# A change to a kernel

A Trainium2 kernel in raw Bass. Each change is traced through the code before it is run; then its result is given, and at the end why.

## The inputs

From the reference program:

~~~python
D_MODEL = 1024
BATCH = 1
SEQ = 512
DEPTH = 2
DEC_BATCH = 8
DEC_SEQ = 4
PAST_LEN = 4096
PAGE_SIZE = 128
N_MIXERS = 2
N_GLA = (DEPTH + 1) // 2
N_HGRN = DEPTH // 2
CHUNK = 64
GLA_HEADS = 4
GLA_KEY_DIM = D_MODEL // 2
GLA_VAL_DIM = D_MODEL
GLA_DK = GLA_KEY_DIM // GLA_HEADS
GLA_DV = GLA_VAL_DIM // GLA_HEADS
GLA_GATE_RANK = 16
GLA_GATE_NORM = 16.0
HGRN_EXPAND = 128
HGRN_HEADS = D_MODEL // HGRN_EXPAND
HGRN_F_DIM = D_MODEL
HGRN_I_DIM = D_MODEL
HGRN_DF = HGRN_F_DIM // HGRN_HEADS
HGRN_DI = HGRN_I_DIM // HGRN_HEADS
D_FF = 2816
PLE_DIM = 256
RMS_EPS = 1e-6
kernel_name = 'hybrid_gla_hgrn2_macaron_step'
_drawn_inputs = setup_inputs
def setup_inputs(seed: int = 0) -> dict:
    key = jax.random.key(seed)
    ks = iter(jax.random.split(key, 40))
    nrm = lambda shape, scale: jax.random.normal(next(ks), shape, jnp.float32) * scale
    gain = lambda shape: 1.0 + nrm(shape, 0.02)
    D = D_MODEL
    gla_in_w = 2 * GLA_KEY_DIM + 2 * GLA_VAL_DIM + GLA_GATE_RANK
    hgrn_in_w = 2 * HGRN_F_DIM + 2 * HGRN_I_DIM
    return {
        'x_prompt': nrm((BATCH, SEQ, D), 1.0),
        'x_sample': nrm((DEC_BATCH, DEC_SEQ, D), 1.0),
        'state_gla': nrm((N_GLA, DEC_BATCH, GLA_HEADS, GLA_DK, GLA_DV), 0.5),
        'state_hgrn': nrm((N_HGRN, DEC_BATCH, HGRN_HEADS, HGRN_DF, HGRN_DI), 0.5),
        'p_prompt': nrm((DEPTH, BATCH, SEQ, PLE_DIM), 1.0),
        'p_sample': nrm((DEPTH, DEC_BATCH, DEC_SEQ, PLE_DIM), 1.0),
        'ffn1_norm': gain((DEPTH, D)),
        'ffn1_w_gu': nrm((DEPTH, D, 2 * D_FF), D ** -0.5),
        'ffn1_w_down': nrm((DEPTH, D_FF, D), D_FF ** -0.5),
        'mix_norm': gain((DEPTH, D)),
        'gla_w_in': nrm((N_GLA, D, gla_in_w), D ** -0.5),
        'gla_w_gk_up': nrm((N_GLA, GLA_GATE_RANK, GLA_KEY_DIM), GLA_GATE_RANK ** -0.5),
        'gla_b_gk': nrm((N_GLA, GLA_KEY_DIM), 0.1),
        'gla_gn': gain((N_GLA, GLA_DV)),
        'gla_w_out': nrm((N_GLA, GLA_VAL_DIM, D), GLA_VAL_DIM ** -0.5),
        'hgrn_w_in': nrm((N_HGRN, D, hgrn_in_w), D ** -0.5),
        'hgrn_gn': gain((N_HGRN, HGRN_DI)),
        'hgrn_w_out': nrm((N_HGRN, HGRN_I_DIM, D), HGRN_I_DIM ** -0.5),
        'hgrn_lower_bounds': nrm((DEPTH, HGRN_F_DIM), 0.1),
        'ffn2_norm': gain((DEPTH, D)),
        'ffn2_w_gu': nrm((DEPTH, D, 2 * D_FF), D ** -0.5),
        'ffn2_w_down': nrm((DEPTH, D_FF, D), D_FF ** -0.5),
        'ple_norm': gain((DEPTH, D)),
        'ple_w_gate': nrm((DEPTH, D, D), D ** -0.5),
        'ple_w_proj': nrm((DEPTH, PLE_DIM, D), PLE_DIM ** -0.5),
        'final_norm': gain((D,)),
    }
def setup_inputs(seed=0):
    import zlib
    import numpy as np
    out = dict(_drawn_inputs(seed))
    spreads = {}
    factors = {'ffn1_norm': 3.729,
     'gla_gn': 15.034,
     'hgrn_gn': 57.296,
     'ffn2_norm': 6.566,
     'ple_norm': 64.0,
     'final_norm': 7.773}
    for name, (base, spread) in spreads.items():
        noise = np.random.default_rng([zlib.crc32(name.encode()), seed]).standard_normal(out[name].shape)
        drawn = base * np.exp(spread * noise) if base else spread * noise
        out[name] = __import__('jax').numpy.asarray(drawn.astype(out[name].dtype))
    for name, factor in factors.items():
        out[name] = (out[name] * factor).astype(out[name].dtype)
    return out
~~~

## The kernel

This version passes the check below. Parts that the changes do not touch are left out, as marked.

~~~python
from contextlib import ExitStack
import concourse.bass as bass
from concourse import mybir
ALU = mybir.AluOpType
ACT = mybir.ActivationFunctionType
F32 = mybir.dt.float32
F32R = mybir.dt.float32r
U32 = mybir.dt.uint32
P = 128
D = 1024
KT_D = D // P
T_PROMPT = 512
N_SEQ, T_SEQ = 8, 4
T_SAMPLE = N_SEQ * T_SEQ
T = T_PROMPT + T_SAMPLE
HALF = T // 2
F_FF = 2816
NF = F_FF // P
PLE = 256
EPS = 1e-6
RING = 4
UNIT = 1024
ROW_GN = 9 * KT_D
ROW_BGK = ROW_GN + 3
ROW_LB = ROW_BGK + 4
VROWS = ROW_LB + 2 * KT_D
# ... lines 27 to 33 stand in the diff
NCH = T_PROMPT // CHUNK
LEVELS = 7
REP = P // T_SAMPLE
LASTTILE = T - P
SROW = P - T_SAMPLE
# ... lines 39 to 44 left out
START = {}
# ... lines 46 to 79 left out
        self.norm = 1 if self.gla else 5
# ... lines 81 to 104 left out
def _build(nc, a, o, ctx):
    def sb(name, shape, dt=F32, where=ctx):
        return where.enter_context(nc.sbuf_tensor(name, shape, dt))
    ps = ctx.enter_context(nc.psum_tensor("ps", [P, 8, 512], F32))
    psf = ps[:].rearrange("p b n -> p (b n)")
    H = sb("h_resid", [P, KT_D, T])
    UH = sb("u_high", [P, KT_D, T], F32R)
    UL = sb("u_low", [P, KT_D, T], F32R)
    RAW = sb("w_raw", [P, RING, UNIT])
    WH = sb("w_high", [P, RING, UNIT], F32R)
    WL = sb("w_low", [P, RING, UNIT], F32R)
# ... lines 116 to 124 left out
    rstd = sb("rstd", [P, T])
    rstdT = sb("rstd_tok", [P, 5])
    ssq = sb("ssq", [P, T])
    tG = sb("t_gate", [P, T])
    tU = sb("t_up", [P, T])
    DEC = sb("decay_chunk", [P, 4, NCH])
    DECS = sb("decay_seq", [P, 4, N_SEQ])
    with ExitStack() as region:
# ... lines 133 to 138 stand in the diff
        YT = sb("y_tok", [P, 5, D], F32, region)
    with ExitStack() as region:
# ... lines 141 to 146 left out
    with ExitStack() as region:
        OHB = sb("o_high_b", [P, 4, T], F32R, region)
    with ExitStack() as region:
        Q = sb("q", [P, 4 * T], F32, region)
        K = sb("k", [P, 4 * T], F32, region)
# ... lines 152 to 180 left out
    with ExitStack() as region:
# ... lines 182 to 184 left out
    ROWS = rstd[0:VROWS, 0:P]
    gains = vecs[:, 0:ROW_GN].rearrange("p (e m) -> p e m", m=KT_D)
    def gain_row(e):
        return 2 * (e % 4) + e // 4 if e < 8 else 8
    gn = vecs[:, ROW_GN:ROW_GN + 3]
    bgk = vecs[:, ROW_BGK:ROW_BGK + 4]
    lbr = vecs[:, ROW_LB:VROWS].rearrange("p (l m) -> p l m", m=KT_D)
# ... lines 192 to 197 stand in the diff
        "diag_mm diag_out sdiag_out slvl_out chunk_exp qin_made ksuf_made ksuf_exp kdec_made dec_made "
        "kd_turned kds_turned vec_turned vec_made kd_out u_mm s_made kmask_made us_mm snew_made o_mm os_mm "
# ... lines 200 to 203 left out
    raw_sem = [s["raw0"], s["raw1"], s["raw2"], s["raw3"]]
    def pair(b):
        return ps[:, b:b + 2, 0:HALF]
    def halves(ap):
        return ap.rearrange("p (a b) -> p a b", a=2)
    def tile_of(t3, m):
        if isinstance(m, int):
            return halves(t3[:, m, :])
        return t3[:, bass.ds(m, 1), :].rearrange("p o (a b) -> p (o a) b", a=2)
    def flat_of(t3, m):
        if isinstance(m, int):
            return t3[:, m, :]
        return t3[:, bass.ds(m, 1), :].rearrange("p o t -> p (o t)")
# ... lines 217 to 252 left out
    def sample_blocks(t, gr, L):
        v = samples(t, gr).rearrange("p (n l) -> p n l", l=2 * L)
        return v[:, :, 0:L], v[:, :, L:2 * L], v[:, :, L - 1:L].to_broadcast([P, gr.NH * 16 // L, L])
    def sample_compact(t, gr, L):
        return t[:, gr.NH * 2 * P:gr.NH * (2 * P + 16)].rearrange("p (n l) -> p n l", l=L)
# ... lines 258 to 271 stand in the diff
            v = w.rearrange("(k p) n -> p k n", p=P)
            return v[:, k0:k1, bass.ds(c0, n)]
# ... lines 274 to 294 stand in the diff
        def state_loads(gr):
            st = a["state_gla"] if gr.gla else a["state_hgrn"]
            for half in range(2):
                if half == 0:
                    sp.wait_ge(s["lvl_mm"], LEVELS * (gr.gi + 1))
                else:
                    sp.wait_ge(s["kdec_made"], gr.gi + 1)
                for h in range(gr.NH):
                    sp.dma_start(S0[:, 4 * half:4 * half + 4, h * gr.V:(h + 1) * gr.V],
                                 st[0, 4 * half:4 * half + 4, gr.h0 + h].rearrange("b k v -> k b v")).then_inc(s["s0_in"], 16)
        def store_states(gr):
            out_p = o["gla_p"] if gr.gla else o["hgrn_p"]
            out_s = o["gla_s"] if gr.gla else o["hgrn_s"]
            sp.wait_ge(s["s_made"], 4 * gr.gi + 4)
            sp.dma_start(out_p[0, 0, gr.h0:gr.h0 + gr.NH].rearrange("h k v -> k h v"),
                         ST[:, 3, :].rearrange("p (h v) -> p h v", h=gr.NH)).then_inc(s["out_state"], 16)
            for half in range(2):
                sp.wait_ge(s["snew_made"], N_SEQ * gr.gi + 4 * half + 4)
# ... lines 313 to 315 left out
        def mix_sources(gr):
            w = a["gla_w_in"][0] if gr.gla else a["hgrn_w_in"][0]
            q0 = gr.h0 * P
            k0 = (512 if gr.gla else 1024) + gr.h0 * P
# ... lines 320 to 368 left out
    def _(pe):
        def weights(slot, k, kind, m0=0, mw=P, kw=P):
            w = WH if kind == "h" else WL
            return w[:, slot, k * kw + m0:k * kw + m0 + mw]
        def unit_ready(n):
            pe.wait_ge(s["lo_made"], n + 1)
        def products(slot, nk, k0, kt_total, bank, xh, xl, m0=0, kw=P, before=None, w0=0, cut=HALF):
            for k in range(nk):
                kk = k0 + k
                if before is not None:
                    before(kk)
                for part, (wk, x) in enumerate((("h", xh), ("h", xl), ("l", xh))):
                    for hf, (t0, t1) in enumerate(((0, cut), (cut, T))):
                        mm = pe.matmul(ps[:, bank + hf, 0:t1 - t0], weights(slot, w0 + k, wk, m0, P, kw),
                                       x[:, kk - w0, t0:t1],
                                       start=(kk == 0 and part == 0), stop=(kk == kt_total - 1 and part == 2))
            return mm
        def wait_u(e):
            def before(kk):
                pe.wait_ge(s["u_done"], 8 * e + kk + 1)
            return before
        def norm(e, by_token=False):
            pe.wait_ge(s["ssq_added"], 8 * e + 8)
            pe.wait_ge(s["h_done"], 8 * e + 7)
            for hf in range(2):
                mm = pe.matmul(ps[:, 4 + hf, 0:HALF], ones[:, :], ssq[:, hf * HALF:(hf + 1) * HALF], start=True, stop=True)
            if by_token:
                for c in range(5):
                    t0 = c * P if c < 4 else LASTTILE
                    mm = pe.matmul(ps[:, 4, 300 + c:301 + c], ssq[:, t0:t0 + P], ones[:, 0:1], start=True, stop=True)
# ... lines 399 to 437 stand in the diff
                down_tile(1, m4, False)
        def feature_tile(gr, j, n):
            e = gr.norm
            b = gr.feat_bank(j)
            if j < 2 and gr.g == 0:
                pe.wait_ge(s["h_done"], 8 * e + 6)
            elif gr.g == 0 and j == 2:
                pe.wait_ge(s["h_done"], 8 * e + 8)
                pe.wait_ge(s["rstd_done"], e + 1)
                pe.wait_ge(s["feat_out"], gr.feat0 + j - 1)
            elif j == gr.nfeat:
# ... lines 449 to 469 left out
            products(n % RING, KT_D, 0, KT_D, b, UH, UL,
                     before=wait_u(e) if j == 0 and gr.g == 0 else None,
# ... lines 472 to 496 left out
        def values(gr, u, n):
            unit_ready(n)
            for c in range(5):
# ... lines 500 to 506 left out
                for k in range(2):
                    kk = 2 * u + k
# ... lines 509 to 659 left out
        def out_proj(l):
# ... lines 661 to 663 left out
            def first_half(m):
                def before(kk):
# ... lines 666 to 668 left out
            def second_half(m):
                def before(kk):
# ... lines 671 to 760 left out
        def turn_out(c, m):
            cols = P if c < 4 else T_SAMPLE
# ... lines 763 to 772 left out
        for c in range(5):
            cols = P if c < 4 else T_SAMPLE
            tokens = rstd[:, c // 2 * P:c // 2 * P + P] if c % 2 else ssq[:, c * P:c * P + cols]
            mm = pe.matmul(ps[0:cols, 6, c:c + 1], tokens, ones[:, 0:1], start=True, stop=True)
        mm.then_inc(s["norm_mm"], 1)
        for c in range(3, 5):
# ... lines 779 to 782 left out
            for m in range(KT_D):
                mm = turn_out(c, m)
# ... lines 785 to 799 stand in the diff
            act.activation((tG, tU)[m % 2][:, :], H[:, m, :], ACT.Square).then_inc(s["sq_done"], 1)
        def scaled_out(m):
            act.activation(YF[:, m, :], H[:, m, :], ACT.Copy, scale=gain_of(8, m)).then_inc(s["y_even"], 1)
            act.wait_ge(s["y_even"], m + 1)
            act.activation(odd_chunks(YF[:, m, :]), odd_chunks(H[:, m, :], -1), ACT.Copy, scale=gain_of(8, m))\
               .then_inc(s["y_made"], 1)
        def high_out(e, m):
            act.activation(UH[:, m, :], H[:, m, :], ACT.Copy, scale=gain_of(e, m)).then_inc(s["uh_done"], 1)
        def tile_out(e, m, mc):
            act.wait_ge(s["h_done"], m + (8 * e + 1))
            if not isinstance(m, int) or 8 * e + m >= 2:
                act.wait_ge(s["ssq_added"], m + (8 * e - 1))
            if not isinstance(m, int):
                act.wait_ge(s["pool_const"], 1)
            if e < 8:
                act.activation(flat_of(UH, m), flat_of(H, m), ACT.Copy,
                               scale=gain_of(e, m)).then_inc(s["uh_done"], 1)
            act.activation((tG, tU)[mc % 2][:, :], flat_of(H, m), ACT.Square).then_inc(s["sq_done"], 1)
        def gain_of(e, m):
            return gains[:, gain_row(e), m:m + 1] if isinstance(m, int) else \
                gains[:, gain_row(e), bass.ds(m, 1)]
        def norm(e, by_token=False):
            act.preload_act_table_set("natural_log_exp_and_others")
            act.wait_ge(s["norm_mm"], e + 1)
            if by_token:
                act.activation(rstdT[:, :], ps[:, 4, 300:305], ACT.Ln, bias=consts[:, 0:1], scale=1.0 / D).then_inc(s["ln_done"], 1)
            act.activation(halves(rstd[:, :]), pair(4), ACT.Ln, bias=consts[:, 0:1], scale=1.0 / D).then_inc(s["ln_done"], 1)
            done = e + 1 + (e > 0) + (e > 4)
            act.wait_ge(s["ln_done"], done)
            if by_token:
                act.activation(rstdT[:, :], rstdT[:, :], ACT.Exp, scale=-0.5)
# ... lines 831 to 860 stand in the diff
                ahead(n)
                if j == 0 and gr.g == 0:
                    norm(gr.norm, True)
# ... lines 864 to 892 left out
        def values_out(gr, tiles):
            act.wait_ge(s["mm_units"], gr.v_unit + 4)
            act.wait_ge(s["rstd_done"], gr.norm + 1)
            for c in tiles:
                if c < 4:
                    ins = act.activation(V[:, c, :], ps[:, V_BANKS[c], :], ACT.Copy, scale=rstdT[:, c:c + 1])
                else:
                    for j in range(REP):
                        ins = act.activation(V[32 * j:32 * j + 32, c, :], ps[SROW:P, V_BANKS[c], :], ACT.Copy,
                                             scale=rstdT[SROW:P, c:c + 1])
# ... lines 903 to 938 left out
        def gate_end(gr):
            k = gr.gi - 1
            ex = GX[:, :]
            kk = K[:, :]
# ... lines 943 to 1019 left out
        def ple(l):
            e, n = 4 * l + 3, START["ple", l]
            for i, m in enumerate(PLE_ORDER):
# ... lines 1023 to 1038 left out
                if m == KT_D - 1 and l == 0:
                    act.wait_ge(s["mm_units"], n + len(PLE_ORDER))
# ... lines 1041 to 1053 left out
        for src in [a[nm].rearrange("l (m p) -> (l m) p", p=P) for nm in ("ffn1_norm", "mix_norm", "ffn2_norm", "ple_norm")] + \
                [a["final_norm"].rearrange("(m p) -> m p", p=P)] + \
                [a[nm].rearrange("l (m p) -> (l m) p", p=P) for nm in ("gla_gn", "hgrn_gn", "gla_b_gk", "hgrn_lower_bounds")]:
            k = src.shape[0]
            act.dma_start(ROWS[rows:rows + k, :], src).then_inc(s["const_dma"], 16)
            rows += k
        act.wait_ge(s["pool_const"], 1)
        act.wait_ge(s["vec_made"], 1)
# ... lines 1062 to 1068 stand in the diff
        act.activation(lbd[:, 2, :], lbd[:, 1, :], ACT.Exp, scale=-1.0).then_inc(s["lb_b"], 1)
        act.wait_ge(s["lb_b"], 2)
        act.activation(lbd[:, 5, :], lbd[:, 2, :], ACT.Ln, bias=consts[:, 1:2]).then_inc(s["lb_c"], 1)
        for l in range(2):
            ffn(2 * l)
# ... lines 1074 to 1077 left out
            ffn(2 * l + 1)
# ... lines 1079 to 1081 left out
        act.activation(rstdT[:, 0:4], ps[:, 6, 0:4], ACT.Ln, bias=consts[:, 0:1], scale=1.0 / D).then_inc(s["ln_done"], 1)
        act.activation(rstdT[0:T_SAMPLE, 4:5], ps[0:T_SAMPLE, 6, 4:5], ACT.Ln, bias=consts[0:T_SAMPLE, 0:1], scale=1.0 / D)\
           .then_inc(s["ln_done"], 1)
        act.wait_ge(s["ln_done"], N_LN)
        act.activation(rstdT[:, 0:4], rstdT[:, 0:4], ACT.Exp, scale=-0.5).then_inc(s["rstd_done"], 1)
        act.activation(rstdT[0:T_SAMPLE, 4:5], rstdT[0:T_SAMPLE, 4:5], ACT.Exp, scale=-0.5).then_inc(s["rstd_done"], 1)
        act.wait_ge(s["rstd_done"], 10)
        for c in (1, 3):
            act.wait_ge(s["y_turned"], c + 1)
# ... lines 1091 to 1105 stand in the diff
            dve.wait_ge(s["uh_done"], m + (8 * e + 1))
            sc = gains[:, gain_row(e), m:m + 1] if isinstance(m, int) else gains[:, gain_row(e), bass.ds(m, 1)]
            dve.scalar_tensor_tensor(out=flat_of(UL, m), in0=flat_of(H, m), scalar=sc,
                                     in1=flat_of(UH, m).bitcast(F32), op0=ALU.mult, op1=ALU.subtract)\
# ... lines 1110 to 1143 stand in the diff
            src = pair(gr.feat_bank(j))
            if scale is None:
                dve.tensor_tensor(halves(dst), src, halves(rstd[:, :]), ALU.mult).then_inc(s["feat_out"], 1)
            else:
                dve.scalar_tensor_tensor(out=halves(dst), in0=src, scalar=scale, in1=halves(rstd[:, :]),
                                         op0=ALU.mult, op1=ALU.mult).then_inc(s["feat_out"], 1)
        def head_out(gr, j, n, t, h, scale):
            dve.wait_ge(s["mm_units"], n + 1)
            dve.wait_ge(s["rstd_done"], gr.norm + 1)
# ... lines 1153 to 1405 left out
                dve.tensor_tensor(tile_of(H, m), pair(OUT_BANKS[m]), tile_of(H, m), ALU.add).then_inc(s["h_done"], 1)
# ... lines 1407 to 1409 left out
        def ple(l):
# ... lines 1411 to 1415 left out
                dve.tensor_tensor(H[:, m, :], H[:, m, :], GT[:, m, :], ALU.add).then_inc(s["h_done"], 1)
            for i, m in enumerate(PLE_ORDER):
# ... lines 1418 to 1424 left out
                if m is not None:
# ... lines 1426 to 1432 left out
                    if m == 0:
                        for kt in range(2):
                            dve.wait_ge(s["p_hi"], 2 * l + kt + 1)
                            dve.tensor_tensor(PL[:, kt, :], PT[:, kt, :], PH[:, kt, :].bitcast(F32), ALU.subtract).then_inc(s["p_lo"], 1)
                    continue
                for j in range(4 * (i - 2), 4 * (i - 2) + 4):
                    if j % 4 == 3:
                        dve.wait_ge(s["mm_units"], n + i + 1)
                    else:
                        dve.wait_ge(s["ple_mm"], 6 * l + 3 * (j // 4) + j % 4 + 1)
                    dve.tensor_copy(halves(PX[:, j, :]), pair(2 * ((j + 2) % 4))).then_inc(s["p_out"], 1)
# ... lines 1444 to 1448 left out
        def x_out(m):
            dve.wait_ge(s["x_turned"], m + 1)
            dve.tensor_copy(H[:, m, :], psf[:, 1024 * (m % 4):1024 * (m % 4) + T]).then_inc(s["h_done"], 1)
# ... lines 1452 to 1454 left out
        for m in range(KT_D):
            if m + 1 < KT_D:
                x_out(m + 1)
# ... lines 1458 to 1464 stand in the diff
        dve.tensor_tensor(seqmask[:, :, 0:2], seqmask[:, :, 0:2], seqmask[:, :, 2:4], ALU.add).then_inc(s["seqmask_made"], 1)
        dve.wait_ge(s["seqmask_made"], 1)
        dve.tensor_tensor(seqmask[:, :, 0:1], seqmask[:, :, 0:1], seqmask[:, :, 1:2], ALU.add).then_inc(s["seqmask_made"], 1)
        dve.wait_ge(s["lb_a"], 1)
        dve.tensor_scalar(lbd[:, 4, :], lbd[:, 0, :], -1.0, None, ALU.mult).then_inc(s["lb_a"], 1)
        def bounds():
            dve.wait_ge(s["lb_a"], 2)
            dve.wait_ge(s["lb_c"], 1)
            dve.scalar_tensor_tensor(out=LLB, in0=lbd[:, 4, :], scalar=0.0, in1=lbd[:, 5, :], op0=ALU.min, op1=ALU.subtract)\
# ... lines 1474 to 1488 left out
        dve.tensor_copy(rstd[:, 0:2 * P].rearrange("p (a t) -> p a t", a=2), odd_chunks(ssq[:, :], -1)).then_inc(s["ssq_turned"], 1)
        dve.wait_ge(s["rstd_done"], 10)
        for c in (0, 2, 4):
            rows = P if c < 4 else T_SAMPLE
            dve.wait_ge(s["y_turned"], c + 1)
            dve.tensor_scalar(YT[0:rows, c, :], psf[0:rows, 1024 * (c % 4):1024 * (c % 4) + D], rstdT[0:rows, c:c + 1],
                              None, ALU.mult).then_inc(s["y_out_v"], 1)
    @block.gpsimd
    def _(pool):
        def square_in(e, m, mc, first):
            pool.wait_ge(s["sq_done"], m + (8 * e + 1))
            if first:
                pool.tensor_copy(ssq[:, :], (tG, tU)[mc % 2][:, :]).then_inc(s["ssq_added"], 1)
            else:
                pool.wait_ge(s["ssq_added"], m + 8 * e)
                pool.tensor_tensor(ssq[:, :], ssq[:, :], (tG, tU)[mc % 2][:, :], ALU.add).then_inc(s["ssq_added"], 1)
        def squares(e):
# ... lines 1506 to 1515 stand in the diff
            if gr.g == 0:
                pool.wait_ge(s["h_done"], 8 * gr.norm + 8)
# ... lines 1518 to 1521 left out
            if gr.g == 0:
                pool.wait_ge(s["ssq_added"], 8 * gr.norm + 8)
            else:
                pool.wait_ge(s["lvl_mm"], LEVELS * gi)
            pool.memset(tU[:, 0:P], 0.0).then_inc(s["kt_zero"], 1)
# ... lines 1527 to 1611 left out
~~~

## The check

Each version is built for the chip and then run in the instruction-level simulator with its race detector on. The run must end, and the outputs must be finite and agree with the reference within bounds. A version can fail by a data race, a semaphore race, a deadlock, NaN or inf, wrong values, a read of memory that it has not written, or a refusal by the build. The simulator fills memory that was never written with NaN and refuses most reads of bytes that still belong to an earlier tile.

## Change 1, to the kernel above

~~~diff
--- before.py
+++ after.py
@@ -27,7 +27,10 @@
 N_VEC_LOADS = 9
 N_LN = 12
 DOWN_KT = [(0, 8), (8, 16), (16, 22)]
-UP_UNITS = 2 * NF
+PLAIN = 2
+NK = NF - PLAIN
+KH = KT_D // 2
+UP_UNITS = 2 * PLAIN
 DOWN_UNITS = 3 * KT_D
 FFN_UNITS = UP_UNITS + DOWN_UNITS
 CHUNK = 128
@@ -133,6 +136,14 @@
         HH = sb("hid_high", [P, NF, T], F32R, region)
         HL = sb("hid_low", [P, NF, T], F32R, region)
     with ExitStack() as region:
+        sb("al6_free", [P, NF * T - 4 * 512 - 8 * KH * HALF], F32, region)
+        SUM = sb("w_sums", [P, 4, 512], F32, region)
+        TD = sb("u_diffs", [P, 4, 2, KH * HALF], F32R, region)
+        HID = sb("hidden", [P, NF, T], F32, region)
+    with ExitStack() as region:
+        sb("al7_free", [P, NF * T - 8 * KH * HALF], F32, region)
+        TDF = sb("u_diffs_full", [P, 4, 2, KH * HALF], F32, region)
+    with ExitStack() as region:
         XIN = sb("x_tok", [P, 5, D], F32, region)
     with ExitStack() as region:
         YF = sb("y_feat", [P, KT_D, T], F32, region)
@@ -192,6 +203,7 @@
     names = (
         "raw0 raw1 raw2 raw3 hi_made lo_made mm_units pc masks_made const_dma x_in w_gkup_in p_in s0_in out_y "
         "out_state dve_const pool_const ident_made x_turned h_done uh_done sq_done u_done ssq_added norm_mm "
+        "b11_made diff_u diff_hi diff_lo sums_made sum_hi sum_lo prod_mm part_copied prod_out down_scaled "
         "ln_done rstd_done tg_done up_evicted silu_done hid_mul hid_hi hid_done feat_out v_out lb_a lb_b lb_c "
         "lb_done gk_mm x_out x_made gate_abs gate_exp gate_ln ls_made c_made kx_made gd_made gd_abs gd_exp "
         "gd_ln k_made gate_made q_made kt_zero wup_zero k0_made diff_made ek_made eq_made kt_made qt_made lvl_mm lvl_out "
@@ -258,14 +270,32 @@
     DK, EQ = EX[:, 0:2 * T], EX[:, 2 * T:4 * T]
     def p_sample_col(kt):
         return HALF + 32 + kt * T_SAMPLE
+    T3, T2, T1, T4 = range(4)
+    S3, S1, S2, S4 = range(4)
+    P7 = ssq[:, 0:HALF]
+    def pair_slots(base, k):
+        n = (base + 2 * k) % RING
+        return (n, n + 1) if n < RING - 1 else (0, RING - 1)
+    def pair_loads(base, F, k, slot):
+        n = base + (slot - base) % RING
+        return 16 * (n // RING + 1 + (NK // 2) * F + k // 2 + 1)
+    def loads(n):
+        return 16 * (n // RING + 1 + (NK // 2) * sum(n >= START["ffn", f] + UP_UNITS for f in range(4)))
+    def half_slot(w, base, h, n=1):
+        return w[:, (base + h // 2) % RING, (h % 2) * 512:(h % 2) * 512 + n * 512]
+    def nth(F, per, k, i):
+        return per * (NK * F + k) + i
+    def prod_no(F, k, i):
+        n = 7 * k + {"P1": 0, "P2": 2, "P6": 3, "P7": 4, "P5": 5, "P4": 6, "P3": 8}[i]
+        return 7 * NK * F + max(n, 1)
     block = ctx.enter_context(nc.Block())
     @block.sync
     def _(sp):
         def load_unit(base, i, j, src, nkt, width):
             n = base + j
             slot = n % RING
-            if not isinstance(i, int) or n + i >= RING:
-                sp.wait_ge(s["lo_made"], i + (n - RING + 1))
+            if n >= RING:
+                sp.wait_ge(s["lo_made"], n - RING + 1)
             sp.dma_start(RAW[:, slot, 0:nkt * width].rearrange("p (k n) -> p k n", k=nkt), src)\
               .then_inc(raw_sem[slot], 16)
         def cols(w, k0, k1, c0, n):
@@ -274,21 +304,21 @@
         def ffn(F):
             l, base = F // 2, START["ffn", F]
             gu, dn = w_gu[F % 2][l], w_dn[F % 2][l]
-            def up_body(i, off):
-                for j in range(4):
-                    f2, up = j // 2, j % 2
-                    load_unit(base, off, j, cols(gu, 0, KT_D, i * (2 * P) + (f2 * P + up * F_FF), P), KT_D, P)
-            if F == 0:
-                for j in range(RING):
-                    load_unit(0, 0, j, cols(gu, 0, KT_D, (j // 2) * P + (j % 2) * F_FF, P), KT_D, P)
-            else:
-                up_body(0, 0)
-            with sp.Fori(1, NF // 2) as i:
-                up_body(i, i * 4)
-            with sp.Fori(0, 2) as i:
-                for m4 in range(4):
-                    for u, (k0, k1) in enumerate(DOWN_KT):
-                        load_unit(base + UP_UNITS, i * 12, m4 * 3 + u, cols(dn, k0, k1, i * (4 * P) + m4 * P, P), k1 - k0, P)
+            for j in range(UP_UNITS):
+                load_unit(base, 0, j, cols(gu, 0, KT_D, (j // 2) * P + (j % 2) * F_FF, P), KT_D, P)
+            for k in range(NK):
+                g, u = pair_slots(base, k)
+                if k >= 2:
+                    sp.wait_ge(s["sums_made"], nth(F, 3, k - 2, 3))
+                else:
+                    sp.wait_ge(s["lo_made"], base + 2 * k + 2)
+                for slot, c0 in ((g, 0), (u, F_FF)):
+                    sp.dma_start(RAW[:, slot, :].rearrange("p (k n) -> p k n", k=KT_D), cols(gu, 0, KT_D, c0 + (k + PLAIN) * P, P))\
+                      .then_inc(raw_sem[slot], 16)
+            sp.wait_ge(s["sums_made"], nth(F, 3, NK - 1, 3))
+            for m in range(KT_D):
+                for u, (k0, k1) in enumerate(DOWN_KT):
+                    load_unit(base + UP_UNITS, 0, m * 3 + u, cols(dn, k0, k1, m * P, P), k1 - k0, P)
         def token_loads():
             sp.dma_start(XIN[:, 0:4, :], a["x_prompt"][0].rearrange("(c p) d -> p c d", p=P)).then_inc(s["x_in"], 16)
             sp.dma_start(XIN[0:T_SAMPLE, 4, :], a["x_sample"].rearrange("b t d -> (b t) d")).then_inc(s["x_in"], 16)
@@ -399,39 +429,75 @@
             mm.then_inc(s["norm_mm"], 1)
         def ffn(F):
             base, e = START["ffn", F], 2 * F
-            def chunk(f, n, slot, first):
-                bank = 4 * (slot // 2)
-                if first and bank == 0:
+            down = base + UP_UNITS
+            def chunk(f):
+                bank = 4 * f
+                if f == 0:
                     pe.wait_ge(s["h_done"], 8 * e + 6)
-                elif first:
+                else:
                     pe.wait_ge(s["h_done"], 8 * e + 8)
                     pe.wait_ge(s["rstd_done"], e + 1)
-                else:
-                    pe.wait_ge(s["up_evicted"], f + (NF * F - 1))
                 for up in range(2):
-                    unit_ready(n + up)
-                    products((base + slot + up) % RING, KT_D, 0, KT_D, bank + 2 * up, UH, UL,
-                             before=wait_u(e) if first and bank == 0 else None).then_inc(s["mm_units"], 1)
-                    if first and bank == 0 and up == 0:
+                    n = base + 2 * f + up
+                    unit_ready(n)
+                    products(n % RING, KT_D, 0, KT_D, bank + 2 * up, UH, UL,
+                             before=wait_u(e) if f == 0 else None).then_inc(s["mm_units"], 1)
+                    if f == 0 and up == 0:
                         norm(e)
-            for c in range(2):
-                chunk(c, base + 2 * c, 2 * c, True)
-            with pe.Fori(1, NF // 2) as i:
-                for c in range(2):
-                    chunk(i * 2 + c, i * 4 + (base + 2 * c), 2 * c, False)
-            base += UP_UNITS
+            def block_of(x, kh, th):
+                return lambda k: x[:, kh * KH + k, th * HALF:(th + 1) * HALF]
+            def diff(t):
+                return [lambda k, p=p: TD[:, t, p, k * HALF:(k + 1) * HALF] for p in range(2)]
+            def product(h, xh, xl, bank, start):
+                for k in range(KH):
+                    for part, (w, x) in enumerate(((WH, xh), (WH, xl), (WL, xh))):
+                        mm = pe.matmul(ps[:, bank, 0:HALF], half_slot(w, base, h)[:, k * P:(k + 1) * P], x(k),
+                                       start=start and k == 0 and part == 0, stop=k == KH - 1 and part == 2,
+                                       skip_group_check=True)
+                mm.then_inc(s["prod_mm"], 1)
+            def last_product(k):
+                pe.wait_ge(s["sum_lo"], nth(F, 5, k, 5))
+                pe.wait_ge(s["prod_out"], nth(F, 4, k, 2))
+                product(5, block_of(UH, 1, 1), block_of(UL, 1, 1), 4 * (k % 2) + 1, False)
+            chunk(0)
+            chunk(1)
+            for k in range(NK):
+                b = 4 * (k % 2)
+                if k < PLAIN:
+                    pe.wait_ge(s["tg_done"], PLAIN * F + k + 1)
+                    pe.wait_ge(s["up_evicted"], PLAIN * F + k + 1)
+                else:
+                    pe.wait_ge(s["prod_out"], nth(F, 4, k - 2, 4))
+                pe.wait_ge(s["sum_lo"], nth(F, 5, k, 1))
+                product(0, block_of(UH, 0, 0), block_of(UL, 0, 0), b, True)
+                if k:
+                    last_product(k - 1)
+                product(1, block_of(UH, 1, 0), block_of(UL, 1, 0), b, False)
+                if k == 0:
+                    pe.wait_ge(s["diff_lo"], 4 * F + 4)
+                pe.wait_ge(s["sum_lo"], nth(F, 5, k, 2))
+                pe.wait_ge(s["part_copied"], nth(F, 3, k, 1))
+                product(4, *diff(T2), b + 1, False)
+                pe.wait_ge(s["sum_lo"], nth(F, 5, k, 3))
+                product(2, *diff(T3), b + 3, True)
+                pe.wait_ge(s["part_copied"], nth(F, 3, k, 2))
+                product(3, *diff(T1), b + 1, False)
+                pe.wait_ge(s["sum_lo"], nth(F, 5, k, 4))
+                product(6, *diff(T4), b + 2, False)
             def down_tile(i, m4, first):
                 if first:
-                    pe.wait_ge(s["up_evicted"], NF * F + (NF - 1 if m4 < 2 else NF))
+                    pe.wait_ge(s["prod_out"], nth(F, 4, NK - 2 if m4 < 2 else NK - 1, 4))
                 else:
                     pe.wait_ge(s["h_done"], 8 * (e + 1) + m4 + 1)
                 for u, (k0, k1) in enumerate(DOWN_KT):
-                    n = m4 * 3 + u
-                    unit_ready(i * 12 + (base + n))
+                    n = down + 12 * i + m4 * 3 + u
+                    unit_ready(n)
                     def before(kk):
                         if first and m4 == 0:
                             pe.wait_ge(s["hid_done"], NF * F + kk + 1)
-                    products((base + n) % RING, k1 - k0, k0, NF, 2 * m4, HH, HL, before=before).then_inc(s["mm_units"], 1)
+                            if kk == 4:
+                                last_product(NK - 1)
+                    products(n % RING, k1 - k0, k0, NF, 2 * m4, HH, HL, before=before).then_inc(s["mm_units"], 1)
             for m4 in range(4):
                 down_tile(0, m4, True)
             for m4 in range(4):
@@ -785,15 +851,16 @@
             mm.then_inc(s["y_turned"], 1)
     @block.scalar
     def _(act):
-        def high(base, i, j=0):
-            n = base + j
+        def high(n):
             slot = n % RING
-            act.wait_ge(raw_sem[slot], q16(i, n))
-            if not isinstance(i, int) or n >= RING:
-                act.wait_ge(s["mm_units"], i + (n - RING + 1))
+            act.wait_ge(raw_sem[slot], loads(n))
+            F = sum(n >= START["ffn", f] + UP_UNITS for f in range(4)) - 1
+            j = n - START["ffn", max(F, 0)] - UP_UNITS
+            if F >= 0 and j < RING:
+                act.wait_ge(s["prod_mm"], prod_no(F, NK - 1, ("P2", "P5", "P3", "P4")[j]))
+            elif n >= RING:
+                act.wait_ge(s["mm_units"], n - RING + 1)
             act.activation(WH[:, slot, :], RAW[:, slot, :], ACT.Copy).then_inc(s["hi_made"], 1)
-        def q16(i, n):
-            return (i // 4) * 16 + 16 * (n // RING + 1) if isinstance(i, int) else i * 4 + 16 * (n // RING + 1)
         def square_out(e, m):
             act.wait_ge(s["h_done"], 8 * e + m + 1)
             act.wait_ge(s["ssq_added"], 8 * e + m - 1)
@@ -831,30 +898,118 @@
             act.activation(rstd[:, :], rstd[:, :], ACT.Exp, scale=-0.5).then_inc(s["rstd_done"], 1)
         def ffn(F):
             base, e = START["ffn", F], 2 * F
-            def chunk(i4, f, j, first=False):
-                high(base, i4, j + 2)
-                high(base, i4, j + 3)
-                if first:
-                    norm(e)
-                act.wait_ge(s["tg_done"], f + (NF * F + 1))
+            def wait_raw(k, i):
+                slot = pair_slots(base, k)[i]
+                act.wait_ge(raw_sem[slot], pair_loads(base, F, k, slot))
+                return slot
+            def wait_free(k, before, plain):
+                if k == 0:
+                    act.wait_ge(s["mm_units"], base + plain + 1)
+                else:
+                    act.wait_ge(s["prod_mm"], prod_no(F, k - 1, before))
+            def high_rows(k):
+                g = wait_raw(k, 0)
+                wait_free(k, "P2", 0)
+                act.activation(half_slot(WH, base, 0, 2), RAW[:, g, :], ACT.Copy).then_inc(s["sum_hi"], 1)
+            def high_sum2(k):
+                wait_free(k, "P6", 2)
+                act.wait_ge(s["sums_made"], nth(F, 3, k, 2))
+                act.activation(half_slot(WH, base, 4), SUM[:, S2, :], ACT.Copy).then_inc(s["sum_hi"], 1)
+            def high_sums(k):
+                wait_free(k, "P5", 1)
+                act.wait_ge(s["sums_made"], nth(F, 3, k, 1))
+                act.activation(half_slot(WH, base, 2, 2), SUM[:, S3:S1 + 1, :].rearrange("p i n -> p (i n)"), ACT.Copy)\
+                   .then_inc(s["sum_hi"], 1)
+            def high_corner(k):
+                u = wait_raw(k, 1)
+                wait_free(k, "P4", 3)
+                act.activation(half_slot(WH, base, 6), RAW[:, u, 512:1024], ACT.Copy).then_inc(s["sum_hi"], 1)
+            def high_sum4(k):
+                wait_free(k, "P3", 2)
+                act.wait_ge(s["sums_made"], nth(F, 3, k, 3))
+                act.activation(half_slot(WH, base, 5), SUM[:, S4, :], ACT.Copy).then_inc(s["sum_hi"], 1)
+            def part_copy(k, i):
+                b = 4 * (k % 2) + i
+                act.wait_ge(s["prod_mm"], prod_no(F, k, ("P1", "P6")[i]))
+                if k >= 2:
+                    act.wait_ge(s["prod_out"], nth(F, 4, k - 2, 4))
+                act.activation(ps[:, b + 1, 0:HALF], ps[:, b, 0:HALF], ACT.Copy).then_inc(s["part_copied"], 1)
+            def part7(k):
+                act.wait_ge(s["prod_mm"], prod_no(F, k, "P7"))
+                if k:
+                    act.wait_ge(s["prod_out"], nth(F, 4, k - 1, 3))
+                act.activation(P7, ps[:, 4 * (k % 2) + 3, 0:HALF], ACT.Copy).then_inc(s["part_copied"], 1)
+            def up_out(f):
+                if f or F:
+                    act.wait_ge(s["hid_mul"], NF * F + f)
+                act.wait_ge(s["mm_units"], base + 2 * f + 2)
+                act.wait_ge(s["pool_const"], 1)
+                act.activation(halves(tU[:, :]), pair(4 * f + 2), ACT.Copy, scale=-1.0).then_inc(s["up_evicted"], 1)
+            def silu(f):
+                if f < PLAIN:
+                    act.wait_ge(s["tg_done"], PLAIN * F + f + 1)
+                else:
+                    act.wait_ge(s["prod_out"], nth(F, 4, f - PLAIN, 4))
                 act.activation(tG[:, :], tG[:, :], ACT.Silu).then_inc(s["silu_done"], 1)
-                act.wait_ge(s["hid_mul"], f + (NF * F + 1))
-                act.wait_ge(s["pool_const"], 1)
-                act.activation(flat_of(HH, f), tU[:, :], ACT.Copy).then_inc(s["hid_hi"], 1)
-            chunk(0, 0, 0, True)
-            chunk(0, 1, 2)
-            with act.Fori(1, NF // 2) as i:
-                for c in range(2):
-                    chunk(i * 4, i * 2 + c, 2 * c)
-            base += UP_UNITS
-            with act.Fori(0, 2) as i:
-                for m4 in range(4):
-                    for u in range(3):
-                        high(base, i * 12, 3 * m4 + u + 2)
-                    tile_out(e + 1, i * 4 + m4, m4)
+            def hid_high(f):
+                act.wait_ge(s["hid_mul"], NF * F + f + 1)
+                if f >= 2:
+                    act.wait_ge(s["sum_lo"], nth(F, 5, NK - 1, 5))
+                if f >= 6:
+                    act.wait_ge(s["prod_mm"], prod_no(F, NK - 1, ("P7", "P6", "P5", "P4")[(f - 6) // 4]))
+                act.activation(HH[:, f, :], HID[:, f, :], ACT.Copy).then_inc(s["hid_hi"], 1)
+            high(base + 2)
+            high(base + 3)
+            for i in range(KH):
+                act.wait_ge(s["h_done"], 8 * e + i + 1)
+                act.activation(SUM[:, i, 0:HALF], H[:, i, 0:HALF], ACT.Copy, scale=gain_of(e, i)).then_inc(s["b11_made"], 1)
+            norm(e)
+            for i, (t, sign) in enumerate(((T1, -1.0), (T2, -1.0), (T3, 1.0), (T4, -1.0))):
+                act.wait_ge(s["diff_u"], 16 * F + 4 * i + 4)
+                act.activation(TD[:, t, 0, :], TDF[:, t, 1, :], ACT.Copy, scale=sign).then_inc(s["diff_hi"], 1)
+            high_rows(0)
+            up_out(0)
+            silu(0)
+            high_sum2(0)
+            high_sums(0)
+            for k in range(NK):
+                high_corner(k)
+                if k == 0:
+                    up_out(1)
+                    silu(1)
+                part_copy(k, 0)
+                high_sum4(k)
+                if k:
+                    silu(k + PLAIN - 1)
+                if k + 1 < NK:
+                    high_rows(k + 1)
+                else:
+                    high(base + UP_UNITS)
+                    for f in (0, 1):
+                        hid_high(f)
+                part_copy(k, 1)
+                part7(k)
+                if k + 1 < NK:
+                    high_sum2(k + 1)
+                    high_sums(k + 1)
+            for f in range(2, 6):
+                hid_high(f)
+            high(base + UP_UNITS + 1)
+            for f in range(6, 13):
+                hid_high(f)
+            silu(NF - 1)
+            for f in range(13, NF):
+                hid_high(f)
+                if f == 16:
+                    high(base + UP_UNITS + 2)
+            for m in range(KT_D):
+                for u in range(3):
+                    if 3 * m + u:
+                        high(base + UP_UNITS + 3 * m + u + 2)
+                tile_out(e + 1, m, m)
         def ahead(n):
             if n + 2 < N_UNITS:
-                high(n + 2, 0)
+                high(n + 2)
         def features(gr):
             n = gr.start
             for j in range(gr.nfeat):
@@ -1062,7 +1217,7 @@
         for m in range(KT_D):
             tile_out(0, m, m)
             if m in (1, 4):
-                high(m // 4, 0)
+                high(m // 4)
         act.wait_ge(s["lb_a"], 1)
         act.activation(lbd[:, 1, :], lbd[:, 0, :], ACT.Abs).then_inc(s["lb_b"], 1)
         act.wait_ge(s["lb_b"], 1)
@@ -1091,15 +1246,14 @@
             act.activation(YT[:, c, :], psf[:, 1024 * c:1024 * c + D], ACT.Copy, scale=rstdT[:, c:c + 1]).then_inc(s["y_out_a"], 1)
     @block.vector
     def _(dve):
-        def low(base, i, j=0):
-            n = base + j
+        def low(n):
             slot = n % RING
-            dve.wait_ge(s["hi_made"], i + (n + 1))
+            dve.wait_ge(s["hi_made"], n + 1)
             dve.tensor_tensor(WL[:, slot, :], RAW[:, slot, :], WH[:, slot, :].bitcast(F32), ALU.subtract)\
                .then_inc(s["lo_made"], 1)
         def ahead(n):
             if n + 2 < N_UNITS:
-                low(n + 2, 0)
+                low(n + 2)
         def tile_low(e, m):
             if e == 8:
                 return
@@ -1110,34 +1264,143 @@
                .then_inc(s["u_done"], 1)
         def ffn(F):
             base, e = START["ffn", F], 2 * F
-            def chunk(i4, f, j):
-                bank = 2 * j
-                if not isinstance(f, int) or NF * F + f > 0:
-                    dve.wait_ge(s["hid_done"], f + NF * F)
-                low(base, i4, j + 2)
-                low(base, i4, j + 3)
-                dve.wait_ge(s["mm_units"], i4 + (base + j + 2))
+            t1, t2 = slice(0, HALF), slice(HALF, T)
+            def gate_out(f):
+                if f or F:
+                    dve.wait_ge(s["hid_mul"], NF * F + f)
+                dve.wait_ge(s["mm_units"], base + 2 * f + 2)
                 dve.wait_ge(s["rstd_done"], e + 1)
-                dve.tensor_tensor(halves(tG[:, :]), pair(bank), halves(rstd[:, :]), ALU.mult).then_inc(s["tg_done"], 1)
-                dve.tensor_tensor(halves(tU[:, :]), pair(bank + 2), halves(rstd[:, :]), ALU.mult).then_inc(s["up_evicted"], 1)
-                dve.wait_ge(s["hid_hi"], f + (NF * F + 1))
-                dve.tensor_tensor(flat_of(HL, f), tU[:, :], flat_of(HH, f).bitcast(F32), ALU.subtract)\
-                   .then_inc(s["hid_done"], 1)
-            for c in range(2):
-                chunk(0, c, 2 * c)
-            with dve.Fori(1, NF // 2) as i:
-                for c in range(2):
-                    chunk(i * 4, i * 2 + c, 2 * c)
-            base += UP_UNITS
-            with dve.Fori(0, 2) as i:
-                for m4 in range(4):
-                    for u in range(3):
-                        low(base, i * 12, 3 * m4 + u + 2)
-                    m = i * 4 + m4
-                    dve.wait_ge(s["mm_units"], i * 12 + (base + 3 * m4 + 3))
-                    dve.scalar_tensor_tensor(out=tile_of(H, m), in0=pair(2 * m4), scalar=0.5, in1=tile_of(H, m),
-                                             op0=ALU.mult, op1=ALU.add).then_inc(s["h_done"], 1)
-                    tile_low(e + 1, m)
+                dve.tensor_tensor(halves(tG[:, :]), pair(4 * f), halves(rstd[:, :]), ALU.mult).then_inc(s["tg_done"], 1)
+            def diffs():
+                def td(t, i):
+                    return TDF[:, t, 1, i * HALF:(i + 1) * HALF]
+                for i in range(KH):
+                    dve.wait_ge(s["b11_made"], 4 * F + i + 1)
+                    dve.scalar_tensor_tensor(out=td(T1, i), in0=H[:, i, t2], scalar=gains[:, gain_row(e), i:i + 1],
+                                             in1=SUM[:, i, 0:HALF], op0=ALU.mult, op1=ALU.subtract).then_inc(s["diff_u"], 1)
+                for i in range(KH):
+                    dve.wait_ge(s["diff_u"], 16 * F + i + 1)
+                    dve.scalar_tensor_tensor(out=td(T2, i), in0=H[:, KH + i, t2], scalar=gains[:, gain_row(e), KH + i:KH + i + 1],
+                                             in1=td(T1, i), op0=ALU.mult, op1=ALU.subtract).then_inc(s["diff_u"], 1)
+                for i in range(KH):
+                    dve.wait_ge(s["diff_u"], 16 * F + 4 + i + 1)
+                    dve.tensor_tensor(td(T3, i), td(T2, i), SUM[:, i, 0:HALF], ALU.subtract).then_inc(s["diff_u"], 1)
+                for i in range(KH):
+                    dve.scalar_tensor_tensor(out=td(T4, i), in0=H[:, KH + i, t1], scalar=gains[:, gain_row(e), KH + i:KH + i + 1],
+                                             in1=td(T2, i), op0=ALU.mult, op1=ALU.subtract).then_inc(s["diff_u"], 1)
+            def diffs_low():
+                dve.wait_ge(s["diff_u"], 16 * F + 16)
+                for i, (t, sign) in enumerate(((T1, -1.0), (T2, -1.0), (T3, 1.0), (T4, -1.0))):
+                    dve.wait_ge(s["diff_hi"], 4 * F + i + 1)
+                    dve.scalar_tensor_tensor(out=TD[:, t, 1, :], in0=TDF[:, t, 1, :], scalar=sign,
+                                             in1=TD[:, t, 0, :].bitcast(F32), op0=ALU.mult, op1=ALU.subtract)\
+                       .then_inc(s["diff_lo"], 1)
+            def sums(k):
+                g, u = pair_slots(base, k)
+                for slot in (g, u):
+                    dve.wait_ge(raw_sem[slot], pair_loads(base, F, k, slot))
+                if k:
+                    dve.wait_ge(s["sum_lo"], nth(F, 5, k - 1, 3))
+                else:
+                    dve.wait_ge(s["diff_u"], 16 * F + 12)
+                corners = bass.AP(RAW[:, 0, 0:1].tensor, RAW[:, g, 0:1].offset,
+                                  [list(RAW[:, 0, 0:1].ap[0]), [(u - g) * UNIT + 512, 2], [1, 512]])
+                dve.tensor_tensor(SUM[:, S3:S1 + 1, :], corners,
+                                  RAW[:, u, 0:512].rearrange("p (o n) -> p o n", o=1).to_broadcast([P, 2, 512]), ALU.add)\
+                   .then_inc(s["sums_made"], 1)
+            def sum2(k):
+                g, u = pair_slots(base, k)
+                dve.wait_ge(s["sums_made"], nth(F, 3, k, 1))
+                if k:
+                    dve.wait_ge(s["sum_lo"], nth(F, 5, k - 1, 2))
+                dve.tensor_tensor(SUM[:, S2, :], SUM[:, S1, :], RAW[:, g, 0:512], ALU.add).then_inc(s["sums_made"], 1)
+            def sum4(k):
+                g, u = pair_slots(base, k)
+                dve.wait_ge(s["sums_made"], nth(F, 3, k, 2))
+                if k:
+                    dve.wait_ge(s["sum_lo"], nth(F, 5, k - 1, 5))
+                dve.tensor_tensor(SUM[:, S4, :], SUM[:, S2, :], RAW[:, g, 512:1024], ALU.add).then_inc(s["sums_made"], 1)
+            def low_part(k, i):
+                g, u = pair_slots(base, k)
+                h, n, src = ((0, 2, RAW[:, g, :]), (4, 1, SUM[:, S2, :]),
+                             (2, 2, SUM[:, S3:S1 + 1, :].rearrange("p i n -> p (i n)")),
+                             (6, 1, RAW[:, u, 512:1024]), (5, 1, SUM[:, S4, :]))[i]
+                dve.wait_ge(s["sum_hi"], nth(F, 5, k, i + 1))
+                dve.tensor_tensor(half_slot(WL, base, h, n), src, half_slot(WH, base, h, n).bitcast(F32), ALU.subtract)\
+                   .then_inc(s["sum_lo"], 1)
+            def out11(k):
+                dve.wait_ge(s["hid_mul"], NF * F + PLAIN + k)
+                dve.wait_ge(s["prod_mm"], prod_no(F, k, "P2"))
+                dve.tensor_tensor(tG[:, t1], ps[:, 4 * (k % 2), 0:HALF], rstd[:, t1], ALU.mult).then_inc(s["prod_out"], 1)
+            def out22(k):
+                b = 4 * (k % 2)
+                dve.wait_ge(s["prod_mm"], prod_no(F, k, "P5"))
+                dve.wait_ge(s["part_copied"], nth(F, 3, k, 3))
+                dve.tensor_tensor(tU[:, t2], ps[:, b + 1, 0:HALF], P7, ALU.add).then_inc(s["prod_out"], 1)
+            def out21(k):
+                b = 4 * (k % 2)
+                dve.wait_ge(s["prod_mm"], prod_no(F, k, "P4"))
+                dve.tensor_tensor(tU[:, t1], ps[:, b + 2, 0:HALF], P7, ALU.add).then_inc(s["prod_out"], 1)
+            def out12(k):
+                dve.wait_ge(s["prod_mm"], prod_no(F, k, "P3"))
+                dve.tensor_tensor(tG[:, t2], ps[:, 4 * (k % 2) + 1, 0:HALF], rstd[:, t2], ALU.mult).then_inc(s["prod_out"], 1)
+            def hid_low(f):
+                dve.wait_ge(s["hid_hi"], NF * F + f + 1)
+                dve.tensor_tensor(HL[:, f, :], HID[:, f, :], HH[:, f, :].bitcast(F32), ALU.subtract).then_inc(s["hid_done"], 1)
+            low(base + 2)
+            low(base + 3)
+            diffs()
+            gate_out(0)
+            diffs_low()
+            sums(0)
+            low_part(0, 0)
+            sum2(0)
+            low_part(0, 1)
+            gate_out(1)
+            for k in range(NK):
+                if k:
+                    out21(k - 1)
+                low_part(k, 2)
+                low_part(k, 3)
+                sum4(k)
+                if k:
+                    out12(k - 1)
+                low_part(k, 4)
+                if k + 1 < NK:
+                    sums(k + 1)
+                    low_part(k + 1, 0)
+                else:
+                    low(base + UP_UNITS)
+                out11(k)
+                if k + 1 < NK:
+                    sum2(k + 1)
+                    low_part(k + 1, 1)
+                else:
+                    for f in range(4):
+                        hid_low(f)
+                out22(k)
+            out21(NK - 1)
+            for f in (4, 5):
+                hid_low(f)
+            low(base + UP_UNITS + 1)
+            for f in range(6, 10):
+                hid_low(f)
+            out12(NK - 1)
+            for f in range(10, NF):
+                hid_low(f)
+                if f == 16:
+                    low(base + UP_UNITS + 2)
+            for m in range(KT_D):
+                for u in range(3):
+                    if 3 * m + u:
+                        low(base + UP_UNITS + 3 * m + u + 2)
+                dve.wait_ge(s["mm_units"], base + UP_UNITS + 3 * m + 3)
+                b = 2 * (m % 4)
+                dve.scalar_tensor_tensor(out=pair(b), in0=pair(b), scalar=-0.5, in1=halves(rstd[:, :]),
+                                         op0=ALU.mult, op1=ALU.mult).then_inc(s["down_scaled"], 1)
+                dve.wait_ge(s["down_scaled"], KT_D * F + m + 1)
+                dve.tensor_tensor(tile_of(H, m), pair(b), tile_of(H, m), ALU.add).then_inc(s["h_done"], 1)
+                tile_low(e + 1, m)
         def feature_out(gr, j, n, dst, scale=None):
             dve.wait_ge(s["mm_units"], n + 1)
             dve.wait_ge(s["rstd_done"], gr.norm + 1)
@@ -1458,7 +1721,7 @@
             dve.wait_ge(s["h_done"], m + 1)
             tile_low(0, m)
             if m in (1, 5):
-                low(m // 4, 0)
+                low(m // 4)
         dve.wait_ge(s["vec_made"], 1)
         dve.tensor_tensor(lbd[:, 0, :], lbr[:, 0, :], lbr[:, 1, :], ALU.subtract).then_inc(s["lb_a"], 1)
         dve.wait_ge(s["masks_made"], 3)
@@ -1506,10 +1769,13 @@
             for m in range(KT_D):
                 square_in(e, m, m, m == 0)
         def ffn(F):
-            with pool.Fori(0, NF) as f:
-                pool.wait_ge(s["silu_done"], f + (NF * F + 1))
-                pool.wait_ge(s["up_evicted"], f + (NF * F + 1))
-                pool.tensor_tensor(tU[:, :], tG[:, :], tU[:, :], ALU.mult).then_inc(s["hid_mul"], 1)
+            for f in range(NF):
+                if f < PLAIN:
+                    pool.wait_ge(s["up_evicted"], PLAIN * F + f + 1)
+                else:
+                    pool.wait_ge(s["prod_out"], nth(F, 4, f - PLAIN, 4))
+                pool.wait_ge(s["silu_done"], NF * F + f + 1)
+                pool.tensor_tensor(HID[:, f, :], tG[:, :], tU[:, :], ALU.mult).then_inc(s["hid_mul"], 1)
             squares(2 * F + 1)
         def mix(gr):
             gi, NH = gr.gi, gr.NH
~~~

### Trace

1. The hunks, in order.
 - Constants: `PLAIN = 2`, `NK = 20`, `KH = 4`, `UP_UNITS = 4`.
 - Overlays: `SUM`, `TD`, `HID`, `TDF` in the region of `HH`/`HL`.
 - New semaphores: `prod_mm`, `part_copied`, `prod_out`, `sum_hi`, `sum_lo`, `sums_made` and others.
 - Helpers: `pair_slots`, `pair_loads`, `loads`, `half_slot`, `nth`, `prod_no`.
 - Sync: pair loads into two `RAW` slots.
 - Tensor: two plain chunks, then 20 rounds of seven block products over banks b..b+3, b = 0 or 4.
 - Scalar: `high`, weight parts, PSUM copies, silu, hidden highs.
 - Vector: `low`, diffs, sums, outputs, down with a factor -0.5 and `rstd`.
 - Pool: writes `HID` instead of `tU`.

2. Is the algebra right? Name A11, A12 the two halves of the gate unit and A21, A22 those of the up unit. `corners` starts at g and steps `(u - g) * UNIT + 512`, so it reads A11 and A22. This gives S3 = A11+A21, S1 = A22+A21, S2 = S1+A11, S4 = S2+A12. With the up rows negated this is Winograd's scheme. The scalars -1, -1, 1, -1 turn the differences into -T1, -T2, T3, T4. The output block for gate, second token half, is P1+P6+P5+P3. It needs P1 alone, without P2. The negated up cancels in `scalar=-0.5`, and `in1=halves(rstd[:, :])` supplies the missing `rstd`. The algebra closes.

3. Overlays. `HH` has 22·544 = 11968 elements. `TD` and `TDF` both start at 11968-8704 = 3264, and `SUM` at 1216. `HID` starts at 11968, where `HL` starts. `hid_low` subtracts in place at equal offsets. `SUM` begins inside tile f = 2, and `hid_high` for f >= 2 waits `sum_lo` at `nth(F, 5, NK - 1, 5)`, after the last use of `SUM`. `TD` begins exactly at f = 6, and from there `hid_high` waits for P7, P6, P5 and P4 by t blocks of 2176 elements, four tiles each. That closes.

4. Does `SUM` change owner safely at k = 0? The copies of B11 go to `SUM[:, i, 0:HALF]`. `sums(0)` waits `diff_u` at 16F+12, after the T3 group, the last readers of `SUM`. T4 reads only td(T2). Closed.

5. `prod_mm` counts on the tensor queue, F = 0. Round 0 issues product 0 (count 1, P1), product 1 (2, P2), product 4 (3, P6), product 2 (4, P7), product 3 (5, P5), product 6 (6, P4). Round 1 issues P1 = 7, P3 of round 0 = 8, P2 = 9, P6 = 10, P7 = 11, P5 = 12, P4 = 13. `prod_no(0, 1, "P2")` = 9 and `prod_no(0, 0, "P3")` = 8, both right. A middle trip, k = 10: P1 = 70, P3 of round 9 = 71 = 63+8, P2 = 72. Right. The last trip is taken up in step 9.

6. Bank b in round 0. The tensor engine runs
`product(0, block_of(UH, 0, 0), block_of(UL, 0, 0), b, True)`
then, with k = 0 and no `last_product`,
`product(1, block_of(UH, 1, 0), block_of(UL, 1, 0), b, False)`.
The second adds P2 into bank 0, columns 0:272. The scalar engine meanwhile has to take P1 out of that bank:
`act.wait_ge(s["prod_mm"], prod_no(F, k, ("P1", "P6")[i]))`, which for k = 0, i = 0 is a wait for 1, then
`act.activation(ps[:, b + 1, 0:HALF], ps[:, b, 0:HALF], ACT.Copy)`.
Does anything hold product 1 until that read is done? The tensor wait `part_copied` at `nth(F, 3, k, 1)` = 1 stands after product 1, in front of product 4. Between products 0 and 1 there is no wait at all in round 0.

7. Could another chain order the pair? In the direction copy before P2: the last tensor wait before product 1 is `sum_lo` >= 1, from `low_part(0, 0)`, itself behind `high_rows(0)`. On the scalar queue the copy comes after `high_corner(0)`, `up_out(1)` and `silu(1)`, so that wait says nothing of the copy. In the direction P2 before copy: `silu(1)` waits `tg_done`, behind `gate_out(1)`, whose `mm_units` >= base+4 comes from the plain chunk; `high_corner(0)` waits on `mm_units` too. The only wait on `prod_mm` is for 1, which P1 alone satisfies. Neither direction is ordered. The bank is read by one engine and written by another on the same columns. The Trainium skill's PSUM page says that a TensorE write with a ScalarE read in one bank and quadrant collides and is not arbitrated.

8. Do later rounds close it? In round 1, b = 4: product 0 (count 7), then `last_product(0)` waits `sum_lo` 5 and `prod_out` 2, both of round 0. `out22(0)` follows `part7(0)`, which precedes `part_copy(1, 0)` on the scalar queue. So the copy of round 1 is not covered either, and the same gap exists in all 20 rounds. The second copy, of bank b+1, is guarded by contrast: `pe.wait_ge(s["part_copied"], nth(F, 3, k, 2))` stands before product 3. If P2 has landed first, bank b+1 gets P1+P2 and the result is wrong as well.

9. The last trip. Round 19 ends with P4 = 133+6 = 139. `last_product(NK - 1)` runs once, at kk == 4 of the first down unit, and makes the count 140, since no P1 of a round 20 comes before it. `prod_no(0, 19, "P3")` = 133+8 = 141. `out12(NK - 1)` waits for 141, and so does `high(base + UP_UNITS + 2)`. The next increment is in the following ffn, whose first chunk needs `h_done` from this one. The vector queue stops for ever at `out12(19)`. This is a second certain fault, at the end of the first ffn.

10. Accumulation onto copied data: products into b+1 and b+2 use start False over a ScalarE write. The plain chunks' matmuls wrote those banks at columns 0:272 of all 128 partitions, so the `has_written` bits are set and the products add. Closed.

11. Weighing. Two faults are sure. The unordered P2 write against the scalar copy of bank 0 is met in round 0 of the first ffn. The wait for 141 against 140 increments is met only after all 20 rounds. The race comes first on every schedule, so the forecast is a data race on PSUM bank b; a report of the hang instead remains possible if the detector does not stop at the earlier pair.

Verdict before the run: it fails with a data race (chance of passing: 2 in 100).

### Result

The version failed with a data race.

~~~text
PsumBankConflict: PSUM bank conflict (core 0): Activation READ(ps) and the earlier PE WRITE(ps) both use PSUM bank 0, partitions 0-31, and nothing orders them: the earlier instruction is PE instruction #259 and engine Activation is only synchronized with PE instructions through #247.
Prior Instruction I-1092 :  PE Matmult out=[dt.float32@ps_set:[[4096, 128], [1, 272]]] in=[dt.float32r@u_high_set+3808:[[4352, 128], [1, 272]], dt.float32r@w_low_set+896:[[4096, 128], [1, 128]]] start_tensor_calc=False stop_tensor_calc=True tile_size=(128, 128) tile_position=(0, 0)  update:S[prod_mm]++1
Current Instruction I-19235 : ACT Activation wait:S[prod_mm]>=1 out=[dt.float32@ps_set+512:[[4096, 128], [1, 272]]] in=[dt.float32@ps_set:[[4096, 128], [1, 272]], 0, 1, 0] func=ActivationFunctionType.Copy  update:S[part_copied]++1
~~~

## Trying a fix

Step 6 found this: PE #259 is the last matmul of `product(1, ...)`, and the Activation READ is `part_copy(0, 0)`, synchronized only through #247, the end of `product(0, ...)`. The copy must precede that product. Step 9's wait for 141 is mended too.

~~~diff
--- before.py
+++ after.py
@@ -288,5 +288,5 @@
     def prod_no(F, k, i):
         n = 7 * k + {"P1": 0, "P2": 2, "P6": 3, "P7": 4, "P5": 5, "P4": 6, "P3": 8}[i]
-        return 7 * NK * F + max(n, 1)
+        return 7 * NK * F + min(max(n, 1), 7 * NK)
     block = ctx.enter_context(nc.Block())
     @block.sync
@@ -473,9 +473,9 @@
                 if k:
                     last_product(k - 1)
+                pe.wait_ge(s["part_copied"], nth(F, 3, k, 1))
                 product(1, block_of(UH, 1, 0), block_of(UL, 1, 0), b, False)
                 if k == 0:
                     pe.wait_ge(s["diff_lo"], 4 * F + 4)
                 pe.wait_ge(s["sum_lo"], nth(F, 5, k, 2))
-                pe.wait_ge(s["part_copied"], nth(F, 3, k, 1))
                 product(4, *diff(T2), b + 1, False)
                 pe.wait_ge(s["sum_lo"], nth(F, 5, k, 3))
~~~

The moved wait puts each copy of P1 before P2 in all 20 rounds. The copy needs only P1 and earlier rounds' work, so no cycle forms: `high_rows(k + 1)`, which waits for P2, comes after it. Capping `prod_no` turns 141 into 140, the count `last_product(NK - 1)` reaches, and alters no other number. The remaining risk is a later fault in an overlay or in left-out code that the first stop hid. Chance of passing: 77 in 100.

The patched version passed the check.

The passing run covers the order of copy and P2 and the end of every ffn; the capped count was not run alone, and nothing was run on a chip. The patch cures the race. "The copy needs only P1 and earlier rounds' work" is false: on its queue it also stands behind `high_sums(k)`, which waits for `sums_made` of round k.

## Why change 1 failed

The Trainium skill's PSUM page decides it: accesses by two engines to one bank and quadrant need an order. Before the change, each plain chunk after the first two waited for `up_evicted`, and the ffn copied out no partial sum. A chip can give wrong values: by that page colliding reads mostly return wrong data, and a copy made after P2 would carry P1+P2 into bank `b + 1`.

The trace in hindsight. Step 6 decided it, with step 7 showing that no other chain orders the pair in either direction. The result bears out step 7 for round 0. Step 8's gap in the later rounds follows from the code but was not run unpatched.

Step 9's count holds when recounted from the code. Its hang was never reached in a run, since the race stopped the failing version first. The patched version caps the wait at the 140 increments that arrive.

To carry over. When several products accumulate in one PSUM bank and another engine must copy out a partial sum, check that the next product into the same bank and quadrant is ordered after the copy, directly or through a chain of waits. Where one product is issued a round late, recount the semaphore for the last round too.
